# A change to a kernel

A Trainium2 kernel in raw Bass. Each change is traced through the code before it is run; then its result is given, and at the end why.

## The inputs

From the reference program:

~~~python
D_MODEL = 1024
BATCH = 1
SEQ = 256
DEPTH = 1
PLE_DIM = 256
D_POOL = 512
POOL_WINDOWS = (2, 4, 8, 16)
N_POOL_GROUPS = len(POOL_WINDOWS)
POOL_GROUP = D_POOL // N_POOL_GROUPS
D_ATTN = D_MODEL - D_POOL
N_HEADS = 8
HEAD_DIM = D_ATTN // N_HEADS
MOBA_BLOCK = 256
MOBA_TOPK = 3
Q_CHUNK = 32
NUM_BUCKETS = 32
MAX_DISTANCE = 128
D_FF = 2816
CONV_WIDTH = 3
EPS = 1e-6
D_IN = D_POOL + 3 * D_ATTN
DEPTH_2 = 2
N_MEM = 256
N_MIXERS = 3
HEAD_DIM_2 = 64
MIX_HEADS = 12
MIX_WIDTH = MIX_HEADS * HEAD_DIM_2
XA_HEADS = 4
XA_WIDTH = XA_HEADS * HEAD_DIM_2
OUT_IN = MIX_WIDTH + XA_WIDTH
ROPE_THETA = 500000.0
ROT_DIM = HEAD_DIM_2 // 4
LN_EPS = 1e-5
RMS_EPS = 1e-6
DEEPNORM_ALPHA = (2.0 * DEPTH_2) ** 0.25
DEEPNORM_BETA = (8.0 * DEPTH_2) ** -0.25
NSA_KV_HEADS = 4
NSA_GROUP = MIX_HEADS // NSA_KV_HEADS
NSA_KV_WIDTH = NSA_KV_HEADS * HEAD_DIM_2
CMP_LEN = 32
CMP_STRIDE = 16
CMP_HIDDEN = 128
SEL_BLOCK = 64
SEL_TOPK = 16
WINDOW = 512
NSA_QBLOCK = 32
MLA_Q_RANK = 256
def setup_inputs(seed=0):
    out = dict(first_inputs(seed))
    for name, value in second_inputs(seed + 1).items():
        if name != "x":
            out[name + "_2"] = value
    return out
def setup_inputs(seed=0):
    import zlib
    import numpy as np
    out = dict(_drawn_inputs(seed))
    spreads = {}
    factors = {'conv_b': 3.584,
     'nsa_cmp_pe_2': 6.227,
     'mla_q_norm_2': 8.0,
     'mla_kv_norm_2': 8.0,
     'moe_b_grp_2': 6.314,
     'moe_b_exp_2': 8.0}
    for name, (base, spread) in spreads.items():
        noise = np.random.default_rng([zlib.crc32(name.encode()), seed]).standard_normal(out[name].shape)
        drawn = base * np.exp(spread * noise) if base else spread * noise
        out[name] = __import__('jax').numpy.asarray(drawn.astype(out[name].dtype))
    for name, factor in factors.items():
        out[name] = (out[name] * factor).astype(out[name].dtype)
    return out
~~~

## The kernel

This version passes the check below. Parts that the changes do not touch are left out, as marked.

~~~python
from contextlib import ExitStack
import numpy as np
import concourse.bass as bass
from concourse import mybir
F32 = mybir.dt.float32
I32 = mybir.dt.int32
ALU = mybir.AluOpType
ACT = mybir.ActivationFunctionType
AX = mybir.AxisListType
T, D = 256, 1024
KC = 8
BIG = 1.0e30
DFF = 2816
NJ = DFF // 128
ALPHA = 4.0 ** 0.25
CAP = 64
NCMP = 15
TWO_PI_INV = float(np.float32(1.0 / (2.0 * np.pi)))
MAGIC = float(1.5 * 2.0 ** 23)
def two_pi_parts():
    parts, rest = [], 2.0 * np.pi
    for _ in range(4):
        m, e = np.frexp(rest)
        p = np.ldexp(np.floor(m * 512.0) / 512.0, e)
        parts.append(float(p))
        rest -= p
    return parts
def constants():
    ident = np.eye(128, dtype=np.float32)
    p = np.arange(128)[:, None]
    s = np.arange(256)[None, :]
    causal = np.where(s - 128 <= p, 0.0, BIG).astype(np.float32)
    j = np.arange(384)
    dist = 255 - j
    n = np.maximum(dist, 0)
    nf = np.maximum(n, 1).astype(np.float32)
    large = 16 + (np.log(nf / np.float32(16)) / np.float32(np.log(8.0)) * np.float32(16)).astype(np.int32)
    bucket = np.where(n < 16, n, np.minimum(large, 31))
    onehot = np.zeros((33, 384), np.float32)
    ok = dist >= 0
    onehot[bucket[ok], j[ok]] = -1.0
    onehot[32, ~ok] = BIG
    cnt = np.zeros((4, 16), np.float32)
    for g, w in enumerate((2, 4, 8, 16)):
        cnt[g] = np.float32(1.0) / np.minimum(np.arange(16) + 1, w).astype(np.float32)
    inv = np.concatenate([
        np.float32(500000.0) ** (-np.arange(0, 16, 2, dtype=np.float32) / np.float32(16)),
        np.float32(10000.0) ** (-np.arange(0, 32, 2, dtype=np.float32) / np.float32(32)),
    ]).astype(np.float32)
    end = np.arange(NCMP) * 16 + 31
    t = np.arange(256)
    cok = (end[None, :] <= t[:, None]).astype(np.float32).reshape(2, 128, NCMP).transpose(1, 0, 2)
    rank = np.array([4.0, 3.0, 2.0, 1.0], np.float32)
    row = np.concatenate([inv, cnt.reshape(-1), rank])
    row = np.broadcast_to(row, (128, row.size))
    return np.ascontiguousarray(np.concatenate(
        [ident, causal, np.ascontiguousarray(cok).reshape(128, 30), row, ident[::-1],
         (p < np.arange(128)[None, :]).astype(np.float32), np.ones((128, 128), np.float32),
         np.broadcast_to(np.arange(CAP, dtype=np.float32) - 1000.0, (128, CAP))], axis=1), np.float32), onehot
C_ID, C_MASK, C_COK, C_INV, C_CNT, C_RANK, C_FLIP, C_UP, C_ONE, C_IOTA = 0, 128, 384, 414, 438, 502, 506, 634, 762, 890
C_ALL = C_IOTA + CAP
class Queue:
    def __init__(self, sem, serial=False):
        self.sem, self.count, self.ops, self.seen = sem, 0, [], {}
        self.serial = serial
    def wait(self, *toks):
        for tok in toks:
            if tok is None:
                continue
            if isinstance(tok, list):
                self.wait(*tok)
                continue
            sem, n = tok
            if self.seen.get(sem.name, 0) < n:
                self.seen[sem.name] = n
                self.ops.append(("wait", sem, n))
    def do(self, fn, *toks, inc=True):
        self.wait(*toks)
        if self.serial and self.count:
            self.wait((self.sem, self.count))
        if not inc:
            self.ops.append(("op", fn, None, 0))
            return None
        self.count += 1
        self.ops.append(("op", fn, self.sem, 1))
        return (self.sem, self.count)
    def dma(self, fn, sem, *toks):
        self.wait(*toks)
        self.ops.append(("op", fn, sem, 16))
    def emit(self, eng, ops=None):
        for op in self.ops if ops is None else ops:
            if op[0] == "wait":
                eng.wait_ge(op[1], op[2])
            elif op[0] == "branch":
                n = eng.value_load(op[1], min_val=0, max_val=T)
                with eng.If(n <= CAP):
                    self.emit(eng, op[2])
                with eng.Else():
                    self.emit(eng, op[3])
            elif op[0] == "level":
# ... lines 101 to 108 left out
    def __init__(self, ap):
        self.ap, self.free = ap, []
        Place.made.append(self)
class Ring:
    def __init__(self, places):
        self.places, self.at = places, 0
    def take(self):
        p = self.places[self.at % len(self.places)]
        self.at += 1
        return p
def build(nc, ins, out, const, onehot, scratch):
    ctx = ExitStack()
    Place.made.clear()
    with ctx:
        def sb(name, shape, dt=F32):
            return ctx.enter_context(nc.sbuf_tensor(name, shape, dt))
        def sem(name):
            return ctx.enter_context(nc.semaphore(name))
        PE, V, S, G, SP = (Queue(sem(n)) for n in ("s_pe", "s_dve", "s_act", "s_pool", "s_sp"))
        G.serial = V.serial = S.serial = True
        banks = [Place(ctx.enter_context(nc.psum_tensor(f"ps{i}", [128, 512], F32))) for i in range(8)]
        work = Ring(banks[0:4])
        acc = banks[4:8]
        NSLOT = 5
# ... lines 133 to 139 left out
        def fetch(units):
            got = [stream(*u) for u in units]
            ahead.extend(got)
        def fork(count, tok, short, long):
# ... lines 144 to 165 left out
            join = []
            for k, q in enumerate(queues):
                two = [e[0][k] for e in ends]
                q.count = max(c for c, _, _ in two) + 1
                if q is SP:
                    q.count -= 1
                else:
                    for c, _, ops in two:
                        ops.append(("level", q.count - c))
                    join.append((q.sem, q.count))
                q.seen = {n: min(two[0][1][n], two[1][1][n]) for n in two[0][1] if n in two[1][1]}
                q.ops = start[k][2] + [("branch", count, two[0][2], two[1][2])]
            for p in Place.made:
                p.free = list(join)
            return join
        def stream(*parts):
            if ahead:
                return ahead.pop(0)
            sl = wring.take()
            for dst, src in parts:
                SP.dma(lambda e, d=dst(sl.ap), s=src: e.dma_start(d, s), sl.sem, sl.free)
                sl.n += 16
            sl.free = []
            return sl, (sl.sem, sl.n)
        def cols(w, kc, n0, n):
            return (lambda a: a[:, 0:kc * n].rearrange("p (c n) -> p c n", c=kc),
                    w[:, n0:n0 + n].rearrange("(c p) n -> p c n", p=128))
        def wview(sl, kc, n):
            return sl.ap[:, 0:kc * n].rearrange("p (c n) -> p c n", c=kc)
        x = sb("x", [128, 2, D])
        hT = sb("hT", [128, KC, T])
        yT = sb("yT", [128, KC, T])
        z = sb("z", [128, 2, D])
        cst = sb("cst", [128, C_ALL])
        colv = sb("colv", [128, 112])
        gains = [Place(sb(f"gain{i}", [128, D])) for i in range(2)]
        for i, g in enumerate(gains):
            g.sem, g.n = sem(f"s_g{i}"), 0
        arena = sb("arena", [128, 12360])
        Lb = Ring([Place(sb(f"L{i}", [128, 512])) for i in range(2)])
        Pb = Ring([Place(sb(f"P{i}", [128, 512])) for i in range(3)])
        Tb = Ring([Place(sb(f"PT{i}", [128, 512])) for i in range(3)])
        small = sb("small", [128, 1600])
        mkT = sb("mkT", [128, 2, 2, T])
        mv = sb("mv", [128, 2, 2, T])
        wge = sb("wge", [128, 2, KC, 20])
        bge = sb("bge", [128, 2, 20])
        w2c = sb("w2c", [128, 2, 64])
        ident = cst[:, C_ID:C_ID + 128]
        mask = cst[:, C_MASK:C_MASK + 256]
        cok = cst[:, C_COK:C_COK + 30].rearrange("p (t n) -> p t n", t=2)
        sm_at = [0]
        def sm(n):
            a = small[:, sm_at[0]:sm_at[0] + n]
            sm_at[0] += n
            return a
        ar_at = [0]
        def ar(n):
            a = arena[:, ar_at[0]:ar_at[0] + n]
            ar_at[0] += n
            assert ar_at[0] <= 12360
            return a
        G_MIX, G_FFN, PSC, QN, KN, CW, CB = 0, 8, 16, 20, 22, 23, 89
        s_x, s_cst, s_mem, s_small = sem("s_x"), sem("s_cst"), sem("s_mem"), sem("s_small")
        s_early, s_bias, s_out = sem("s_early"), sem("s_bias"), sem("s_out")
        ar_at[0] = 0
        mem = ar(2 * D).rearrange("p (t d) -> p t d", t=2)
        memT = ar(KC * T).rearrange("p (c t) -> p c t", c=KC)
        rows = ar(128)
        relx = ar(8)
# ... lines 236 to 255 left out
        NROWS = at
# ... lines 257 to 284 left out
        def gain(i, row):
            g = gains[i]
            SP.dma(lambda e, a=g.ap, r=row: e.dma_start(a[:, :], r.partition_broadcast(128)), g.sem, g.free)
            g.n += 16
            g.free = []
            return g, (g.sem, g.n)
        half_pow = sm(8)
        k_pow = G.do(lambda e: e.memset(half_pow, -0.5))
        def rsqrt(dst, src, eps, scale, tok):
            a = V.do(lambda e: e.tensor_scalar(dst, src, scale, eps, ALU.mult, ALU.add), tok)
            n = src.shape[-1]
            return G.do(lambda e: e.tensor_tensor(dst, dst, half_pow[:, 0:n], ALU.pow), a, k_pow)
# ... lines 297 to 299 left out
        flip = [0]
        def evac(dst, src, tok, scale=None, eng=None):
            if eng is None:
                flip[0] ^= 1
                eng = "S" if flip[0] else "V"
            if eng == "S":
                if scale is None:
                    return S.do(lambda e: e.copy(dst, src), tok)
                return S.do(lambda e: e.mul(dst, src, scale), tok)
            if scale is None:
                return V.do(lambda e: e.tensor_copy(dst, src), tok)
            return V.do(lambda e: e.tensor_scalar(dst, src, scale, None, ALU.mult), tok)
        def turn(src, dst, tok, gcol=None, dfree=()):
# ... lines 313 to 331 left out
        def rms_turn(src, tok, gcol, dst, dfree=()):
            for t in range(2):
                a = S.do(lambda e, t=t: e.activation(z[:, t, :], src[:, t, :], ACT.Square,
                                                     accum_out=sq[:, t:t + 1]), tok)
            r = rsqrt(rstd[:, 0:2], sq[:, 0:2], 1e-6, 1.0 / D, a)
            for t in range(2):
                k = V.do(lambda e, t=t: e.tensor_scalar(z[:, t, :], src[:, t, :], rstd[:, t:t + 1], None, ALU.mult), r)
            return turn(z, dst, k, gcol, dfree)
        def lin_tok(lT, ltok, kcs, w, n0, n, use):
            sl, wt = stream(cols(w, kcs, n0, n))
            wv = wview(sl, kcs, n)
            for t in range(2):
                bk = work.take()
                PE.wait(ltok, bk.free, wt)
                for k in range(kcs):
                    d = PE.do(lambda e, b=bk.ap, k=k, t=t: e.matmul(
# ... lines 348 to 352 left out
        def lin_feat(lT, ltok, kcs, w, n0, n, use):
            sl, wt = stream(cols(w, kcs, n0, n))
            wv = wview(sl, kcs, n)
            for c in range(n // 256):
                bk = work.take()
                PE.wait(ltok, bk.free, wt)
                for q in range(2):
                    for k in range(kcs):
# ... lines 361 to 366 left out
        def out_proj(lT, ltok, w, use):
            for hf in range(2):
                d = lin_tok(lT, ltok, KC, w, hf * 512, 512, lambda t, b, tok, hf=hf: use(t, hf, b, tok))
            return d
        def rms_add(g, gtok, ytoks, ss):
            a = V.do(lambda e: e.tensor_reduce(sq[:, 4:6], ss, AX.X, ALU.add), ytoks)
            r = rsqrt(rstd[:, 2:4], sq[:, 4:6], 1e-6, 1.0 / D, a)
            res = []
            for t in range(2):
                k = V.do(lambda e, t=t: e.scalar_tensor_tensor(
                    z[:, t, :], z[:, t, :], rstd[:, 2 + t:3 + t], g.ap[:, :], ALU.mult, ALU.mult), r, gtok)
                k2 = G.do(lambda e, t=t: e.tensor_tensor(x[:, t, :], x[:, t, :], z[:, t, :], ALU.add), k)
                res.append(k2)
            g.free = [k]
            return res
        ss4 = sm(4).rearrange("p (t h) -> p t h", t=2)
        def keep_sq(t, hf, b, tok):
            a = V.do(lambda e: e.tensor_copy(z[:, t, hf * 512:hf * 512 + 512], b[:, :]), tok)
            jk = Lb.take()
            k = S.do(lambda e: e.activation(jk.ap[:, :], z[:, t, hf * 512:hf * 512 + 512], ACT.Square,
                                            accum_out=ss4[:, t, hf:hf + 1]), a, jk.free)
            jk.free = [k]
            return k
        st = sm(24).rearrange("p (t h s) -> p t h s", t=2, h=2)
        mvv = sm(4).rearrange("p (t s) -> p t s", t=2)
        def add_stats(t, hf, b, tok):
            a = V.do(lambda e: e.scalar_tensor_tensor(
                z[:, t, hf * 512:hf * 512 + 512], x[:, t, hf * 512:hf * 512 + 512], ALPHA, b[:, :],
                ALU.mult, ALU.add), tok)
            V.do(lambda e: e.bn_stats(st[:, t, hf, :], z[:, t, hf * 512:hf * 512 + 512]), a)
            return a
# ... lines 398 to 490 left out
        def pair_jobs(heads, make):
            jobs = []
            for h in range(heads):
                for t in range(2):
                    j = make(h, t)
                    j.update(t=t, half=h % 2, pair=h // 2, first=(h % 2 == 0 and t == 0), last=(h % 2 == 1 and t == 1))
                    jobs.append(j)
            return jobs
        def msk(t):
            return (mask[:, 128:256], 128) if t == 0 else (mask[:, 0:256], 256)
        bk = work.take()
# ... lines 502 to 504 left out
        bk.free = [T_col]
# ... lines 506 to 529 left out
        T_trig = S.do(lambda e: e.activation(trig, trig, ACT.Sin), b1)
        def rope(x1, x2, k, lo, hi, heads, tmp, tok, p=128):
            n = hi - lo
            c, s = trig[0:p, 0, k, lo:hi], trig[0:p, 1, k, lo:hi]
# ... lines 534 to 544 left out
        bk = work.take()
# ... lines 546 to 548 left out
        bk.free = [k]
# ... lines 550 to 564 left out
        bk = work.take()
        d = PE.do(lambda e, b=bk.ap: e.transpose(b[:, 0:64], pes[0:64, :], ident[0:64, 0:64]), bk.free)
        T_peT = V.do(lambda e, b=bk.ap: e.tensor_copy(peT, b[:, 0:64]), d)
        bk.free = [T_peT]
# ... lines 569 to 575 left out
            def keep_k(c, b, tok, i=i):
                k = evac(mkT[:, i, :, :], b[:, :].rearrange("p (c t) -> p c t", c=2), tok)
                T_mk.append(k)
                return k
            def keep_v(t, b, tok, i=i):
                k = evac(mv[:, i, t, :], b[:, 0:256], tok)
                T_mk.append(k)
                return k
# ... lines 584 to 593 left out
        def keep(dst, key, scale=None):
            def use(c, b, tok):
                k = evac(dst[:, 2 * c:2 * c + 2, :], b[:, :].rearrange("p (c t) -> p c t", c=2), tok, scale)
                toks[key].append(k)
                return k
            return use
        lin_feat(hT, T_hT, KC, w_in, 512, 512, keep(qT, "q", -0.125))
        lin_feat(hT, T_hT, KC, w_in, 1024, 512, keep(kT, "k"))
        def keep_vt(t, b, tok):
            k = evac(vt[:, t, :], b[:, :], tok)
            toks["v"].append(k)
            return k
# ... lines 606 to 608 left out
        def moba(h, t):
            w = 128 * (t + 1)
            r, c = 64 * (h % 2), h // 2
            bt = btab[:, h, 128:256] if t == 0 else btab[:, h, :]
            return dict(S=[(qT[r:r + 64, c, t * 128:t * 128 + 128], kT[r:r + 64, c, 0:w], w, bt, None)],
                        v=[[vt[:, s, h * 64:h * 64 + 64] for s in range(2)]])
        def moba_out(p, b, tok):
            k = evac(yT[:, 4 + p, :], b[:, 0:256], tok)
            T_y.append(k)
            return k
# ... lines 619 to 641 left out
        def keep_y(t, hf, b, tok):
            k = keep_sq(t, hf, b, tok)
            yk.append(k)
            return k
# ... lines 646 to 648 left out
        ar_at[0] = 0
# ... lines 650 to 659 left out
        for u in range(NJ // 2):
# ... lines 661 to 666 left out
            for q in range(2):
                j = 2 * u + q
                bk = work.take()
                PE.wait(bk.free, wt, T_h2)
                for gv in range(2):
                    for k in range(KC):
# ... lines 673 to 690 left out
        bk = work.take()
# ... lines 692 to 696 left out
        bk.free = [T_pT]
        w_down = ins["w_down"][0]
        for u in range(6):
# ... lines 700 to 703 left out
            for c in range(n):
                j = 4 * u + c
                PE.wait(wt, T_f[j])
                if j == 0:
                    PE.wait(*[b.free for b in acc])
# ... lines 709 to 722 left out
        def keep_sg(t, hf, b, tok):
            k = S.do(lambda e: e.activation(sgm[:, t, hf * 512:hf * 512 + 512], b[:, :], ACT.Sigmoid), tok)
            return k
# ... lines 726 to 728 left out
        sl, wt = stream((lambda a: a[:, 0:2048].rearrange("p (c n) -> p c n", c=2),
                         ins["w_ple"][0].rearrange("(c p) n -> p c n", p=128)))
        wv = wview(sl, 2, 1024)
        for o in range(4):
            t, hf = o // 2, o % 2
            bk = work.take()
            PE.wait(bk.free, wt, T_pT)
            for k in range(2):
                d = PE.do(lambda e, b=bk.ap, k=k, t=t, hf=hf, wv=wv: e.matmul(
# ... lines 738 to 745 left out
        sl.free = [d]
        def cross(i, xqT, tok):
            def make(h, t):
                r, c = 64 * (h % 2), h // 2
                return dict(S=[(xqT[r:r + 64, c, t * 128:t * 128 + 128], mkT[r:r + 64, i, c, :], 256, None, None)],
                            v=[[mv[:, i, s, h * 64:h * 64 + 64] for s in range(2)]])
            def fin(p, b, tok2):
                k = evac(yT[:, 6 + p, :], b[:, 0:256], tok2)
                T_y.append(k)
                return k
            attention(pair_jobs(4, make), [*tok, *T_mk], fin)
        def turn_cols(src, c0, chunks, dst, tok, scale=None, step=128):
            res = []
            for c in range(0, chunks, 2):
# ... lines 760 to 784 left out
        def bc(a, n=4):
            return a.unsqueeze(2).broadcast_to([128, 2, n])
        def first_max(dst, src, mx, tok):
            a = V.do(lambda e: e.tensor_reduce(mx, src, AX.X, ALU.max), tok)
            a = V.do(lambda e: e.tensor_tensor(c4, src, bc(mx), ALU.is_equal), a)
            a = V.do(lambda e: e.tensor_tensor(c4, c4, rank, ALU.mult), a)
            a = V.do(lambda e: e.tensor_reduce(r2[4], c4, AX.X, ALU.max), a)
            return V.do(lambda e: e.tensor_tensor(dst, c4, bc(r2[4]), ALU.is_equal), a)
# ... lines 793 to 795 left out
        def moe(i, tok, after):
# ... lines 797 to 837 left out
            for col, rows_, l, t, first, last in ((0, 128, up, 0, True, True), (16, 128, one, 0, True, False),
                                                  (16, 128, up, 1, False, True), (32, 1, one[:, 0:1], 0, True, False),
                                                  (32, 1, one[:, 0:1], 1, False, True)):
                d = PE.do(lambda e, b=bk.ap, c=col, r=rows_, l=l, t=t, f=first, z_=last: e.matmul(
                    b[0:r, c:c + 16], l, pick[:, t, :, :].rearrange("p g j -> p (g j)"), start=f, stop=z_), inc=last)
            a = V.do(lambda e, b=bk.ap: e.tensor_reduce(most, b[0:1, 32:48], AX.X, ALU.max), d)
            T_most = V.do(lambda e: e.tensor_copy(most_i, most), a)
# ... lines 845 to 850 left out
            order.append(("d", 15))
            def unit(kind, ex):
                if kind == "d":
                    return [(lambda a: a[:, 0:4096].rearrange("p (c n) -> p c n", c=4),
                             ins["moe_w_down_2"][i, ex].rearrange("(c p) n -> p c n", p=128))]
                return [cols(ins["moe_w_gate_2" if kind == "g" else "moe_w_up_2"][i, ex], KC, 0, 512)]
            fetch([unit(*u) for u in order[:NSLOT]])
            todo = list(order)
            def weights(kind, ex):
                assert todo.pop(0) == (kind, ex)
                sl, wt = stream(*unit(kind, ex))
                return sl, wt, wview(sl, 4, 1024) if kind == "d" else wview(sl, KC, 512)
            def short():
                todo[:] = order
                ur, yb = Ring(banks[0:2]), banks[2:4]
                P4 = hT[:, :, :].rearrange("p c t -> p (c t)").rearrange("p (t e s) -> p t e s", t=2, e=16)
                Pg4 = z[:, :, :].rearrange("p t (e s) -> p t e s", e=16)
                kP = []
                for t in range(2):
                    io = cst[:, C_IOTA:C_IOTA + CAP].unsqueeze(1).broadcast_to([128, 16, CAP])
                    pt = pos[:, t * 16:t * 16 + 16].unsqueeze(2).broadcast_to([128, 16, CAP])
                    k = V.do(lambda e, t=t, io=io, pt=pt: e.tensor_tensor(P4[:, t], io, pt, ALU.is_equal), T_pos)
                    kP.append(k)
                for t in range(2):
                    gt = gate[:, t, :].unsqueeze(2).broadcast_to([128, 16, CAP])
                    kG = G.do(lambda e, t=t, gt=gt: e.tensor_tensor(Pg4[:, t], P4[:, t], gt, ALU.mult), kP)
                def gather(p):
                    xg = xgs.take()
                    ks = []
                    for hf in range(2):
                        bk = ur.take()
                        PE.wait(bk.free, kP)
                        for c in range(4):
                            for t in range(2):
                                d = PE.do(lambda e, b=bk.ap, c=c, t=t, kc=4 * hf + c: e.matmul(
                                    b[:, c * 128:c * 128 + 128], x[:, t, kc * 128:kc * 128 + 128],
                                    P4[:, t, 2 * p:2 * p + 2, :].rearrange("p e s -> p (e s)"),
                                    start=(t == 0), stop=(t == 1)), inc=(c == 3 and t == 1))
                        k = evac(xg.ap[:, hf * 512:hf * 512 + 512], bk.ap[:, :], [d, *xg.free])
                        bk.free = [k]
                        ks.append(k)
                    bk, bt = ur.take(), bts.take()
                    PE.wait(bk.free, kG)
                    for t in range(2):
                        d = PE.do(lambda e, b=bk.ap, t=t: e.transpose(
                            b[:, t * 128:t * 128 + 128], Pg4[:, t, 2 * p:2 * p + 2, :].rearrange("p e s -> p (e s)"),
                            ident), inc=(t == 1))
                    kb = evac(bt.ap, bk.ap[:, 0:256], [d, *bt.free])
                    bk.free = [kb]
                    return xg, ks, bt, kb
                def down(ex, hd, kh):
                    sl, wt, wv = weights("d", ex)
                    r = 64 * (ex % 2)
                    PE.wait(wt, kh)
                    if ex % 2 == 0:
                        PE.wait(yb[0].free, yb[1].free)
                    for hf in range(2):
                        for f in range(4):
                            d = PE.do(lambda e, hf=hf, f=f, r=r, wv=wv, hd=hd: e.matmul(
                                yb[hf].ap[r:r + 64, :], hd.ap[:, f * CAP:f * CAP + CAP], wv[:, f, hf * 512:hf * 512 + 512],
                                start=(f == 0), stop=(f == 3)), inc=(hf == 1 and f == 3))
                    sl.free, hd.free = [d], [d]
                    if ex % 2 == 0:
                        return None
                    ye = yes.take()
                    ks = []
                    for hf in range(2):
                        k = evac(ye.ap[:, hf * 512:hf * 512 + 512], yb[hf].ap[:, :], [d, *ye.free])
                        yb[hf].free = [k]
                        ks.append(k)
                    return ye, ks
                def scatter(p, ye, ky, bt, kb):
                    PE.wait(ky, kb)
                    if p == 0:
                        PE.wait(*[b.free for b in acc])
                    for o in range(4):
                        t, hf = o // 2, o % 2
                        d = PE.do(lambda e, o=o, t=t, hf=hf: e.matmul(
                            acc[o].ap[:, :], bt.ap[:, t * 128:t * 128 + 128], ye.ap[:, hf * 512:hf * 512 + 512],
                            start=(p == 0), stop=(p == 7)), inc=(o == 3))
                    ye.free, bt.free = [d], [d]
                got = {0: gather(0)}
                prev, back = None, None
                for ex in range(16):
                    p = ex // 2
                    xg, kx, bt, kb = got[p]
                    sg, gt_, wg = weights("g", ex)
                    su, ut_, wu = weights("u", ex)
                    bk, hd, tm = ur.take(), hds1.take(), tms1.take()
                    PE.wait(bk.free, kx)
                    for gv, wv, wt in ((0, wg, gt_), (1, wu, ut_)):
                        PE.wait(wt)
                        for f in range(4):
                            for k in range(KC):
                                c0 = k * 128 + (ex % 2) * CAP
                                d = PE.do(lambda e, b=bk.ap, gv=gv, f=f, k=k, wv=wv, c0=c0, xg=xg: e.matmul(
                                    b[:, (gv * 4 + f) * CAP:(gv * 4 + f) * CAP + CAP], wv[:, k, f * 128:f * 128 + 128],
                                    xg.ap[:, c0:c0 + CAP], start=(k == 0), stop=(k == KC - 1)),
                                    inc=(f == 3 and k == KC - 1))
                        (sg if gv == 0 else su).free = [d]
                    if ex % 2:
                        xg.free = [d]
                    a = S.do(lambda e, b=bk.ap, t=tm.ap: e.activation(t, b[:, 0:4 * CAP], ACT.Silu), d, tm.free)
                    a = V.do(lambda e, b=bk.ap, t=tm.ap, h=hd.ap: e.tensor_tensor(
                        h, t, b[:, 4 * CAP:8 * CAP], ALU.mult), a, hd.free)
                    tm.free, bk.free = [a], [a]
                    if ex % 2 and p + 1 < 8:
                        got[p + 1] = gather(p + 1)
                    if prev is not None:
                        y = down(*prev)
                        if back is not None:
                            scatter(*back)
                            back = None
                        if y is not None:
                            pp = prev[0] // 2
                            back = (pp, *y, *got[pp][2:4])
                    prev = (ex, hd, a)
                y = down(*prev)
                if back is not None:
                    scatter(*back)
                scatter(7, *y, *got[7][2:4])
                fetch(after)
            def long():
                todo[:] = order
                bk = work.take()
                PE.wait(bk.free)
                for t in range(2):
                    d = PE.do(lambda e, b=bk.ap, t=t: e.transpose(
                        b[0:16, t * 128:t * 128 + 128], gate[:, t, :], ident), inc=(t == 1))
                T_gT = V.do(lambda e, b=bk.ap: e.tensor_copy(gT[0:16, :], b[0:16, 0:256]), d)
                bk.free = [T_gT]
                def down(ex, hd, toks_h):
                    sl, wt, wv = weights("d", ex)
                    PE.wait(wt, *toks_h)
                    if ex == 0:
                        PE.wait(*[b.free for b in acc])
                    for f in range(4):
                        for o in range(4):
                            t, hf = o // 2, o % 2
                            d = PE.do(lambda e, o=o, t=t, hf=hf, f=f, wv=wv, hd=hd.ap: e.matmul(
                                acc[o].ap[:, :], hd[:, f * 256 + t * 128:f * 256 + t * 128 + 128],
                                wv[:, f, hf * 512:hf * 512 + 512], start=(ex == 0 and f == 0),
                                stop=(ex == 15 and f == 3)), inc=(f == 3 and o == 3))
                    sl.free = [d]
                    hd.free = [d]
                prev = None
                for ex in range(16):
                    hd = hds.take()
                    sg, gt_, wg = weights("g", ex)
                    su, ut_, wu = weights("u", ex)
                    bk = work.take()
                    d = PE.do(lambda e, b=bk.ap, ex=ex: e.matmul(
                        b[:, 0:256], ident[0:16, ex:ex + 1].broadcast_to([16, 128]), gT[0:16, :],
                        start=True, stop=True), bk.free, T_gT)
                    gbc = gbcs.take()
                    kb = S.do(lambda e, b=bk.ap, g=gbc.ap: e.copy(g, b[:, 0:256]), d, gbc.free)
                    bk.free = [kb]
                    toks_h = []
                    for f in range(4):
                        bk = work.take()
                        PE.wait(bk.free, gt_, ut_)
                        for gv, wv in ((0, wg), (1, wu)):
                            for k in range(KC):
                                d = PE.do(lambda e, b=bk.ap, gv=gv, wv=wv, k=k, f=f: e.matmul(
                                    b[:, gv * 256:gv * 256 + 256], wv[:, k, f * 128:f * 128 + 128], hT[:, k, :],
                                    start=(k == 0), stop=(k == KC - 1)), inc=(gv == 1 and k == KC - 1))
                        tm = tms.take()
                        a = S.do(lambda e, b=bk.ap, t=tm.ap: e.activation(t, b[:, 0:256], ACT.Silu), d, tm.free)
                        a = V.do(lambda e, b=bk.ap, t=tm.ap: e.tensor_tensor(t, t, b[:, 256:512], ALU.mult), a)
                        bk.free = [a]
                        k = G.do(lambda e, t=tm.ap, g=gbc.ap, h=hd.ap, f=f: e.tensor_tensor(
                            h[:, f * 256:f * 256 + 256], t, g, ALU.mult), a, kb, hd.free)
                        tm.free = [k]
                        toks_h.append(k)
                    gbc.free = [k]
                    sg.free = su.free = [d]
                    if prev is not None:
                        down(*prev)
                    prev = (ex, hd, toks_h)
                down(*prev)
                fetch(after)
# ... lines 1032 to 1041 left out
        ar_at[0] = 0
        NP = 2600
# ... lines 1044 to 1058 left out
            def keep_pj(t, b, tok, c=c, n=n):
                k = evac(pj[:, t, c * 512:c * 512 + n], b[:, 0:n], [tok, *T_ar])
                pv.append(k)
                return k
# ... lines 1063 to 1087 left out
        for kv in range(2):
# ... lines 1089 to 1092 left out
            b2 = [work.take(), work.take()]
            PE.wait(wt, T_kc, b2[0].free, b2[1].free)
            for l in range(32):
                for hf in range(2):
# ... lines 1097 to 1119 left out
        bk = work.take()
# ... lines 1121 to 1125 left out
        bk.free = [T_kcT]
        pc = [ar(180).rearrange("p (h n) -> p h n", h=12) for _ in range(2)]
# ... lines 1128 to 1160 left out
        for c in range(6):
            bk = work.take()
            PE.wait(bk.free, T_pc)
            for q in range(4):
                h, t = 2 * c + q // 2, q % 2
                d = PE.do(lambda e, b=bk.ap, q=q, h=h, t=t: e.transpose(
                    b[0:NCMP, q * 128:q * 128 + 128], pc[t][:, h, :], ident), inc=(q == 3))
            T_PcT = evac(PcT2[c][0:NCMP, :, :],
                         bk.ap[0:NCMP, :].rearrange("p (h t) -> p h t", h=2), d)
            bk.free = [T_PcT]
            pv.append(T_PcT)
        def nsa(h, t):
            mk, w = msk(t)
            r, c, kv = 64 * (h % 2), h // 2, h // 3
            q = qT2[r:r + 64, c, t * 128:t * 128 + 128]
            return dict(
                S=[(q, ksT[r:r + 64, kv + 1 - h % 2, 0:w], w, mk, sgt[:, t, 3 * h + 1:3 * h + 2]),
                   (q, kwT[r:r + 64, kv + 1 - h % 2, 0:w], w, mk, sgt[:, t, 3 * h + 2:3 * h + 3])],
                v=[[pj[:, s, 1536 + kv * 64:1536 + kv * 64 + 64] for s in range(2)],
                   [pj[:, s, 2048 + kv * 64:2048 + kv * 64 + 64] for s in range(2)]],
                extra=[(kcm[1][0:NCMP, kv, :], PcT[h][0:NCMP, t * 128:t * 128 + 128])])
        def mix_out(p, b, tok):
            k = evac(yT[:, p, :], b[:, 0:256], tok)
            T_y.append(k)
            return k
        V.wait(T_gate)
        attention(pair_jobs(12, nsa), [*T_q, *T_ks, *T_kw, *pv, *T_cm, *T_kc], mix_out)
        cross(0, xqT, T_xq)
        def join(i):
            def use(t, hf, b, tok):
                return add_stats(t, hf, b, tok)
            out_proj(yT, list(T_y), ins["w_out_2"][i], use)
            return layer_norm(i, 0)
        T_xa = join(0)
        T_mixed = list(T_xa)
        ar_at[0] = 0
        hds = Ring([Place(ar(1024)) for _ in range(2)])
        gbcs = Ring([Place(ar(256)) for _ in range(2)])
        tms = Ring([Place(ar(256)) for _ in range(3)])
        gT = ar(256)
        ar_at[0] = 0
        xgs = Ring([Place(ar(1024)) for _ in range(2)])
        bts = Ring([Place(ar(256)) for _ in range(3)])
        yes = Ring([Place(ar(1024)) for _ in range(2)])
        hds1 = Ring([Place(ar(256)) for _ in range(2)])
        tms1 = Ring([Place(ar(256)) for _ in range(2)])
        w_m = ins["mla_w_in_2"][0]
        u_uq = (lambda a: a[:, 0:2304].rearrange("p (c n) -> p c n", c=2),
                ins["mla_w_uq_2"][0].rearrange("(c p) n -> p c n", p=128))
        u_ukv = (lambda a: a[:, 0:1536], ins["mla_w_ukv_2"][0])
        T_xb = moe(0, T_xa, [[cols(w_m, KC, 0, 512)], [cols(w_m, KC, 512, 160)], [u_uq], [u_ukv],
                             [cols(ins["w_out_2"][1], KC, 0, 512)]])
        T_y.clear()
        T_xT = turn(x, hT, T_xb)
        ar_at[0] = 0
        pm = ar(2 * 672).rearrange("p (t n) -> p t n", t=2)
        cqT = ar(2 * T).rearrange("p (c t) -> p c t", c=2)
        ckT = ar(T).rearrange("p (c t) -> p c t", c=1)
        xqT2 = ar(2 * T).rearrange("p (c t) -> p c t", c=2)
        qks = [Place(ar(768).rearrange("p (t h d) -> p t h d", t=2, h=4)) for _ in range(2)]
        trq = [ar(64).rearrange("p (h d) -> p h d", h=4) for _ in range(4)]
        vm = ar(2 * 768).rearrange("p (t h d) -> p t h d", t=2, h=12)
        qT3 = ar(12 * T).rearrange("p (h t) -> p h t", h=12)
        kT3 = ar(12 * T).rearrange("p (h t) -> p h t", h=12)
        assert ar_at[0] <= 12360
        pv2 = []
        for n0, n in ((0, 512), (512, 160)):
            def keep_pm(t, b, tok, n0=n0, n=n):
                k = evac(pm[:, t, n0:n0 + n], b[:, 0:n], [tok, *T_xb])
                pv2.append(k)
                return k
            lin_tok(hT, T_xT, KC, w_m, n0, n, keep_pm)
        sqm = sm(4).rearrange("p (n t) -> p n t", n=2)
        rsm = sm(4).rearrange("p (n t) -> p n t", n=2)
        jk = Lb.take()
        S.wait(jk.free)
        for t in range(2):
            for n, (c0, w) in enumerate(((0, 256), (256, 128))):
                a = S.do(lambda e, t=t, n=n, c0=c0, w=w: e.activation(
                    jk.ap[:, 0:w], pm[:, t, c0:c0 + w], ACT.Square, accum_out=sqm[:, n, t:t + 1]), pv2)
        jk.free = [a]
        r0 = rsqrt(rsm[:, 0, :], sqm[:, 0, :], 1e-6, 1.0 / 256, a)
# ... lines 1243 to 1252 left out
        bk = work.take()
# ... lines 1254 to 1260 left out
        bk.free = [k]
        T_cq.append(k)
        bk = work.take()
# ... lines 1264 to 1269 left out
        bk.free = [k]
# ... lines 1271 to 1321 left out
        def mla(h, t):
            mk, w = msk(t)
            return dict(S=[(qT3[0:96, h, t * 128:t * 128 + 128], kT3[0:96, h, 0:w], w, mk, None)],
                        v=[[vm[:, s, h, :] for s in range(2)]])
# ... lines 1326 to 1334 left out
        def _(e):
            SP.emit(e)
        @block.tensor
        def _(e):
            PE.emit(e)
        @block.vector
        def _(e):
            V.emit(e)
        @block.scalar
        def _(e):
            S.emit(e)
        @block.gpsimd
        def _(e):
            G.emit(e)
_INS = ["x", "p", "rel_bias", "g_mix_pre", "g_mix_post", "g_ffn_pre", "g_ffn_post", "w_in", "w_pool", "pool_scale",
# ... lines 1350 to 1353 left out
def kernel(**inputs):
# ... lines 1355 to 1360 left out
    def give(name, a):
        arrays[name] = a
        return nc.dram_tensor(name, a.shape, _mybir.dt.from_np(a.dtype), kind="ExternalInput").ap()
    for name in _INS:
        args[name] = give(f"in_{name}", _np.ascontiguousarray(inputs[name]))
    cst, onehot = constants()
    cst_d, oh_d = give("const_rows", cst), give("const_onehot", onehot)
    scratch = nc.dram_tensor("bias_rows", (8, 384), F32, kind="Internal").ap()
    out = nc.dram_tensor("out", (1, T, D), F32, kind="ExternalOutput").ap()
# ... lines 1370 to 1373 left out
~~~

## The check

Each version is built for the chip and then run in the instruction-level simulator with its race detector on. The run must end, and the outputs must be finite and agree with the reference within bounds. A version can fail by a data race, a semaphore race, a deadlock, NaN or inf, wrong values, a read of memory that it has not written, or a refusal by the build. The simulator fills memory that was never written with NaN and refuses most reads of bytes that still belong to an earlier tile.

## Change 1, to the kernel above

~~~diff
--- before.py
+++ after.py
@@ -3,6 +3,7 @@
 import concourse.bass as bass
 from concourse import mybir
 F32 = mybir.dt.float32
+F32R = mybir.dt.float32r
 I32 = mybir.dt.int32
 ALU = mybir.AluOpType
 ACT = mybir.ActivationFunctionType
@@ -56,9 +57,11 @@
     return np.ascontiguousarray(np.concatenate(
         [ident, causal, np.ascontiguousarray(cok).reshape(128, 30), row, ident[::-1],
          (p < np.arange(128)[None, :]).astype(np.float32), np.ones((128, 128), np.float32),
-         np.broadcast_to(np.arange(CAP, dtype=np.float32) - 1000.0, (128, CAP))], axis=1), np.float32), onehot
+         np.broadcast_to(np.arange(CAP, dtype=np.float32) - 1000.0, (128, CAP)),
+         np.concatenate([np.eye(CAP)] * 2)], axis=1), np.float32), onehot
 C_ID, C_MASK, C_COK, C_INV, C_CNT, C_RANK, C_FLIP, C_UP, C_ONE, C_IOTA = 0, 128, 384, 414, 438, 502, 506, 634, 762, 890
-C_ALL = C_IOTA + CAP
+C_TWO = C_IOTA + CAP
+C_ALL = C_TWO + CAP
 class Queue:
     def __init__(self, sem, serial=False):
         self.sem, self.count, self.ops, self.seen = sem, 0, [], {}
@@ -201,6 +204,10 @@
         gains = [Place(sb(f"gain{i}", [128, D])) for i in range(2)]
         for i, g in enumerate(gains):
             g.sem, g.n = sem(f"s_g{i}"), 0
+        with ExitStack() as same:
+            xgr = [same.enter_context(nc.sbuf_tensor(f"xgr{i}", [128, 2048], F32R)) for i in range(2)]
+            whr = [same.enter_context(nc.sbuf_tensor(f"whr{i}", [128, 2, 512], F32R)) for i in range(3)]
+            wlr = [same.enter_context(nc.sbuf_tensor(f"wlr{i}", [128, 2, 512], F32R)) for i in range(3)]
         arena = sb("arena", [128, 12360])
         Lb = Ring([Place(sb(f"L{i}", [128, 512])) for i in range(2)])
         Pb = Ring([Place(sb(f"P{i}", [128, 512])) for i in range(3)])
@@ -876,6 +883,7 @@
                     kG = G.do(lambda e, t=t, gt=gt: e.tensor_tensor(Pg4[:, t], P4[:, t], gt, ALU.mult), kP)
                 def gather(p):
                     xg = xgs.take()
+                    v = xg.ap.rearrange("p (e k h s) -> p h k e s", e=2, k=KC, h=2)
                     ks = []
                     for hf in range(2):
                         bk = ur.take()
@@ -886,7 +894,12 @@
                                     b[:, c * 128:c * 128 + 128], x[:, t, kc * 128:kc * 128 + 128],
                                     P4[:, t, 2 * p:2 * p + 2, :].rearrange("p e s -> p (e s)"),
                                     start=(t == 0), stop=(t == 1)), inc=(c == 3 and t == 1))
-                        k = evac(xg.ap[:, hf * 512:hf * 512 + 512], bk.ap[:, :], [d, *xg.free])
+                        b4 = bk.ap[:, :].rearrange("p (c e s) -> p c e s", c=4, e=2)
+                        for ee in range(2):
+                            hi, lo = (v[:, h, 4 * hf:4 * hf + 4, ee, :] for h in range(2))
+                            k = S.do(lambda e, hi=hi, b4=b4, ee=ee: e.copy(hi, b4[:, :, ee, :]), d, xg.free)
+                            k = V.do(lambda e, hi=hi, lo=lo, b4=b4, ee=ee: e.tensor_tensor(
+                                lo, b4[:, :, ee, :], hi.bitcast(F32), ALU.subtract), k)
                         bk.free = [k]
                         ks.append(k)
                     bk, bt = ur.take(), bts.take()
@@ -898,8 +911,29 @@
                     kb = evac(bt.ap, bk.ap[:, 0:256], [d, *bt.free])
                     bk.free = [kb]
                     return xg, ks, bt, kb
+                parts, dn, cut = [], {}, [0]
+                def split():
+                    ex, r = divmod(cut[0], 8)
+                    if ex == 16:
+                        return
+                    kind, j = "gu"[r // 4], r % 4
+                    cut[0] += 1
+                    if r == 0 and ex >= 2:
+                        dn[ex - 2] = weights("d", ex - 2)
+                    if j == 0:
+                        now[:] = weights(kind, ex)
+                    sl, wt, wv = now
+                    pc = pieces.take()
+                    hi, lo = pc.ap
+                    src = wv[:, 2 * j:2 * j + 2, :]
+                    a = S.do(lambda e: e.copy(hi[:, :, :], src), wt, pc.free)
+                    k = V.do(lambda e: e.tensor_tensor(lo[:, :, :], src, hi[:, :, :].bitcast(F32), ALU.subtract), a, wt)
+                    if j == 3:
+                        sl.free = [k]
+                    parts.append((pc, k))
+                now = []
                 def down(ex, hd, kh):
-                    sl, wt, wv = weights("d", ex)
+                    sl, wt, wv = dn.pop(ex) if ex in dn else weights("d", ex)
                     r = 64 * (ex % 2)
                     PE.wait(wt, kh)
                     if ex % 2 == 0:
@@ -930,44 +964,57 @@
                             start=(p == 0), stop=(p == 7)), inc=(o == 3))
                     ye.free, bt.free = [d], [d]
                 got = {0: gather(0)}
-                prev, back = None, None
+                prev = None
+                for _ in range(3):
+                    split()
                 for ex in range(16):
                     p = ex // 2
                     xg, kx, bt, kb = got[p]
-                    sg, gt_, wg = weights("g", ex)
-                    su, ut_, wu = weights("u", ex)
-                    bk, hd, tm = ur.take(), hds1.take(), tms1.take()
-                    PE.wait(bk.free, kx)
-                    for gv, wv, wt in ((0, wg, gt_), (1, wu, ut_)):
-                        PE.wait(wt)
-                        for f in range(4):
-                            for k in range(KC):
-                                c0 = k * 128 + (ex % 2) * CAP
-                                d = PE.do(lambda e, b=bk.ap, gv=gv, f=f, k=k, wv=wv, c0=c0, xg=xg: e.matmul(
-                                    b[:, (gv * 4 + f) * CAP:(gv * 4 + f) * CAP + CAP], wv[:, k, f * 128:f * 128 + 128],
-                                    xg.ap[:, c0:c0 + CAP], start=(k == 0), stop=(k == KC - 1)),
-                                    inc=(f == 3 and k == KC - 1))
-                        (sg if gv == 0 else su).free = [d]
+                    raw = []
+                    for gv in range(2):
+                        bk = ur.take()
+                        PE.wait(bk.free, kx)
+                        for j in range(4):
+                            pc, kp = parts.pop(0)
+                            PE.wait(kp)
+                            for q in range(2):
+                                c0 = (ex % 2) * 1024 + (2 * j + q) * 128
+                                for w in pc.ap:
+                                    d = PE.do(lambda e, b=bk.ap, xg=xg.ap, c0=c0, w=w, q=q, f=(j == 0 and q == 0
+                                              and w is pc.ap[0]), z_=(j == 3 and q == 1 and w is pc.ap[1]): e.matmul(
+                                        b[:, :], xg[:, c0:c0 + 128], w[:, q, :], start=f, stop=z_),
+                                        inc=(q == 1 and w is pc.ap[1]))
+                            pc.free = [d]
+                            if gv == 0 or j == 0:
+                                split()
+                        r = (Lb, Pb)[gv].take()
+                        k = evac(r.ap[:, :], bk.ap[:, :], [d, *r.free], eng="SV"[gv])
+                        bk.free = [k]
+                        raw.append((r, k))
                     if ex % 2:
                         xg.free = [d]
+                    for _ in range(3):
+                        split()
+                    y = down(*prev) if prev is not None else None
+                    bk, hd, tm = ur.take(), hds1.take(), tms1.take()
+                    PE.wait(bk.free)
+                    for gv, (r, k) in enumerate(raw):
+                        PE.wait(k)
+                        for f in range(4):
+                            d = PE.do(lambda e, b=bk.ap, o=(gv * 4 + f) * CAP, r=r.ap, f=f: e.matmul(
+                                b[:, o:o + CAP], r[:, f * 128:f * 128 + 128], cst[:, C_TWO:C_TWO + CAP],
+                                start=True, stop=True), inc=(f == 3))
+                        r.free = [d]
                     a = S.do(lambda e, b=bk.ap, t=tm.ap: e.activation(t, b[:, 0:4 * CAP], ACT.Silu), d, tm.free)
                     a = V.do(lambda e, b=bk.ap, t=tm.ap, h=hd.ap: e.tensor_tensor(
                         h, t, b[:, 4 * CAP:8 * CAP], ALU.mult), a, hd.free)
                     tm.free, bk.free = [a], [a]
                     if ex % 2 and p + 1 < 8:
                         got[p + 1] = gather(p + 1)
-                    if prev is not None:
-                        y = down(*prev)
-                        if back is not None:
-                            scatter(*back)
-                            back = None
-                        if y is not None:
-                            pp = prev[0] // 2
-                            back = (pp, *y, *got[pp][2:4])
+                    if y is not None:
+                        scatter(p - 1, *y, *got[p - 1][2:4])
                     prev = (ex, hd, a)
                 y = down(*prev)
-                if back is not None:
-                    scatter(*back)
                 scatter(7, *y, *got[7][2:4])
                 fetch(after)
             def long():
@@ -1198,10 +1245,11 @@
         gbcs = Ring([Place(ar(256)) for _ in range(2)])
         tms = Ring([Place(ar(256)) for _ in range(3)])
         gT = ar(256)
-        ar_at[0] = 0
-        xgs = Ring([Place(ar(1024)) for _ in range(2)])
+        ar_at[0] = 10240
+        xgs = Ring([Place(a[:, :]) for a in xgr])
+        pieces = Ring([Place(a) for a in zip(whr, wlr)])
         bts = Ring([Place(ar(256)) for _ in range(3)])
-        yes = Ring([Place(ar(1024)) for _ in range(2)])
+        yes = Ring([Place(yT[:, 4 * i:4 * i + 4, :].rearrange("p c t -> p (c t)")) for i in range(2)])
         hds1 = Ring([Place(ar(256)) for _ in range(2)])
         tms1 = Ring([Place(ar(256)) for _ in range(2)])
         w_m = ins["mla_w_in_2"][0]
~~~

### Trace

1. Inventory of the hunks.
- `F32R` is a new dtype name.
- `constants` gains 64 columns of two stacked identities. `C_TWO` = 954 - 0 for the start, since `C_IOTA` = 890 and `CAP` = 64, so `C_ALL` = 1018.
- `xgr`, `whr` and `wlr` are allocated and closed before `arena`.
- `gather` writes hi and lo parts of x into `xg` from banks 0 and 1.
- `split` cuts weights into hi and lo pieces and takes the weight slots.
- `down` takes its slot from `dn`.
- The expert loop has x as stationary operand, evacuates to `Lb` and `Pb`, then folds through `C_TWO`. `back` is gone.
- `xgs` and `yes` move, `pieces` is new, and `ar_at` starts at 10240.

2. Constants. The new block is `np.concatenate([np.eye(CAP)] * 2)`, shape 128 by 64, and joins the other 128-row blocks. `cst` is sized by `C_ALL`, and `C_TWO:C_TWO + CAP` is columns 954 to 1017. The DMA that fills `cst` is left out. The added 256 bytes per partition are small, and the weight slot size is left out, so no space total can be formed.

3. Do the early-closed tensors fit under `arena`? `xgr` is 2 x 2048 x 4 = 16384 bytes, and `whr` and `wlr` are 12288 each. The sum is 40960 bytes, or 10240 floats. If the allocator returns to the same address, they cover `arena` 0 to 10240. After `ar_at[0] = 10240`, `bts` takes 768, `hds1` 512 and `tms1` 512, ending at 12032, below 12360. The rings do not overlap.

4. Do older arena users still run when these are written? The first writes are in `gather(0)`, whose `S.do` waits `d`. That matmul waited `kP`, which waited `T_pos`, which follows the layer norm after attention. The first `split` stands behind it on S and on V, both serial. After the moe, `pm` is written with `[tok, *T_xb]`. This closes.

5. `yes` in `yT`: slices `4*i:4*i+4` give 4 x 256 = 1024 floats each. `yT` was last read by `out_proj` on PE. `ye` is written after `d` of a later PE matmul, and matmuls complete in order. Any use inside the left-out moe lines is not visible.

6. Weight order. The original consumption is g0 u0 g1 u1 d0 g2 u2 d1 and so on to g15 u15 d14 d15. `split` makes 3 cuts first and 8 per expert: four in gv 0, one at gv 1 j 0, three after. At ex 0 the cuts reach 11, giving g0 u0 g1. At ex 1 they reach 19; cut 16 calls `weights("d", 0)` and then g2. `down(0)` pops `dn[0]`. At ex 15 the counter starts at 123 and reaches 128 after five cuts, and the rest return. `down(14)` is not in `dn` and takes d14, then d15. The assertion `todo.pop(0) == (kind, ex)` holds for the original order.

7. Slots, five of them. g_n is followed five items later by d_n, u_n by g_(n+2), d_n by u_(n+3). d_0 is freed in `down(0)` at ex 1, and u3 is taken at cut 28, in ex 3. g and u slots are freed at `j == 3` with V's token, which waited S's copy. No DMA is traced before its slot's `free` is set.

8. Pieces, three of them. `parts` holds 3, stays 3 through gv 0 and gv 1 j 0, falls to 0, then three splits restore it. Each `pc.free = [d]` comes before the reuse. `inc=(q == 1 and w is pc.ap[1])` makes the last `d` a token. S waits only on PE work already traced. No cycle appears.

9. Arithmetic. `xg` is (e k h s), so `c0 = (ex % 2) * 1024 + (2 * j + q) * 128` picks 64 hi and 64 lo columns. The output rows 0-63 and 64-127 hold the two parts over w hi and w lo. The fold with two identities gives out[f, s] = r[s, f] + r[64+s, f], at the columns which `Silu` and the product read. Start occurs once per bank in the first product, stop on the last. Values are right.

10. Operands. Both matmul operands are F32R, written as F32R by S and V. Output is 512 fp32, one bank. The V subtraction has one PSUM input, `b4`, and one SBUF input, `hi.bitcast(F32)`. The fold has fp32 operands on both sides. All are legal as printed.

11. Does anything order S and V on the bank in `gather`? Per `hf`, with bank 0 for hf 0:
- S copy ee 0 reads `b4[:, :, 0, :]`, waits `d`, `xg.free`.
- V subtract ee 0 reads the same bank, waits S's token.
- S copy ee 1 reads `b4[:, :, 1, :]`, waits `d`, `xg.free` and S's own previous count.
- V subtract ee 1 waits S's second token.

S's second copy does not wait for V's first subtract. Both become ready when S's first copy ends, and both read bank 0 on all 128 partitions. The Trainium skill's page "PSUM — Partial Sum Buffer" states that a ScalarE read with a VectorE read on one bank and quadrant raises `PSUM_COLLISION`, disjoint columns included. The printed old code gave one `evac` engine per bank here, and `Silu` then product are chained by `a`. So an unordered pair is new, at every gather.

12. Remaining banks. The gv 0 bank is read by S alone, the gv 1 bank by V alone, and the fold bank is taken after `PE.wait(bk.free)`. `raw` tokens guard `Lb` and `Pb`, and `r.free` is set by PE. `hds1` is reused after `down(ex-2)`.

13. `scatter(p - 1, ...)` runs at even ex from 2, with `y` from `down(2p-1)`; p 7 follows the loop. `bts` has three places, and at most two wait. `xgs` entry p-1 is freed at ex 2p-1, before `gather(p+1)` at ex 2p+1.

14. Weighing. Values, slots, weight order and progress hold. The one rule broken by printed lines is step 11, two engines reading one bank with nothing between them. Whether the race check counts two reads is not certain, as no bytes are written by either. The other open point is use of the closed tensors over `arena`. The forecast is a PSUM bank conflict in the first `gather(0)`, with a pass close behind if read pairs are let through.

Verdict before the run: it fails with a data race (chance of passing: 50 in 100).

### Result

The version failed with a data race.

~~~text
PsumBankConflict: PSUM bank conflict (core 0): DVE READ(ps0) and the earlier Activation READ(ps0) both use PSUM bank 0, partitions 0-31, and nothing orders them: the earlier instruction is Activation instruction #246 and engine DVE is only synchronized with Activation instructions through #245.
Prior Instruction I-12501 : ACT TensorCopy wait:S[s_act]>=208 out=[dt.float32r@xgr0_set+1024:[[2048, 128], [128, 4], [1, 64]]] in=[dt.float32@ps0_set+64:[[512, 128], [128, 4], [1, 64]]]  update:S[s_act]++1
Current Instruction I-9438 : DVE TensorTensor wait:S[s_dve]>=545 out=[dt.float32r@xgr0_set+64:[[2048, 128], [128, 4], [1, 64]]] in=[dt.float32@ps0_set:[[512, 128], [128, 4], [1, 64]], dt.float32@xgr0_set:[[2048, 128], [128, 4], [1, 64]]] op=AluOpType.subtract  update:S[s_dve]++1
~~~

## Trying a fix

Step 11 found it: instruction I-12501, waiting s_act>=208, is the ee 1 Activation copy at ps0+64; I-9438 is the ee 0 DVE subtract at ps0. DVE knows Activation only through #245, not #246. Each later copy needs the preceding subtract's token.

~~~diff
--- before.py
+++ after.py
@@ -896,7 +896,8 @@
                                     start=(t == 0), stop=(t == 1)), inc=(c == 3 and t == 1))
                         b4 = bk.ap[:, :].rearrange("p (c e s) -> p c e s", c=4, e=2)
+                        k = d
                         for ee in range(2):
                             hi, lo = (v[:, h, 4 * hf:4 * hf + 4, ee, :] for h in range(2))
-                            k = S.do(lambda e, hi=hi, b4=b4, ee=ee: e.copy(hi, b4[:, :, ee, :]), d, xg.free)
+                            k = S.do(lambda e, hi=hi, b4=b4, ee=ee: e.copy(hi, b4[:, :, ee, :]), k, xg.free)
                             k = V.do(lambda e, hi=hi, lo=lo, b4=b4, ee=ee: e.tensor_tensor(
                                 lo, b4[:, :, ee, :], hi.bitcast(F32), ALU.subtract), k)
~~~

The first copy still waits for d; the second waits for the first subtract, so the bank passes copy, subtract, copy, subtract. The added wait names an instruction traced earlier, so it closes no cycle, and it takes no space. Other banks have one reader or chained readers. The main remaining risk is a second fault after this early stop, in the closed tensors over arena or in the split values; a pass is likelier. Chance of passing: 80 in 100.

The patched version passed the check.

The patched version passed, so with the pair ordered no second fault showed in this check; it was not run on a chip. The patch cures the fault on both `hf` banks. "Each later copy needs the preceding subtract's token" overstates it: letting both subtracts wait for the second copy's token would also order the pair. The printed code shows no other place to mend.

## Why change 1 failed

The deciding rule is in the Trainium skill, page "PSUM — Partial Sum Buffer": two engines must not use one bank and quadrant at once, reads included. The page measures error 1004 and mostly wrong data for colliding reads, so a chip run would be exposed to harm (not run). Before the change one `evac`, on one engine, read each of these banks, and `bk.free` held the next matmul.

The trace in hindsight. Step 11 decided it, with the right pair and bank.

Two steps are partly false. Step 11 puts hf 0 on bank 0, which holds only for even `p`: `ur` takes nine banks from one gather to the next, so for odd `p` hf 0 falls on bank 1. The unordered pair is there either way. Step 7 says "g_n is followed five items later by d_n, u_n by g_(n+2)". By the order in step 6 this fails at both ends: g0 is followed by g2 and u0 by u2, while u14 is followed by d15 and g15 by nothing. The slot finding stands.

Step 14's doubt, whether the check "counts two reads", is settled: it does. Its other doubt, the closed tensors over `arena`, raised no objection in the patched version, which leaves them as they are; that settles nothing about a chip.

Steps 2, 5 and 6 rested partly on left-out lines: the `cst` load, uses of `yT` inside the moe, and the start of `order`.

To carry over. When two engines use one PSUM bank in the same 32-partition quadrant, check that no access by one can run beside an access by the other, even where both only read and the columns are disjoint.
